# A change to a kernel

A Trainium2 kernel in Tile. Each change is traced through the code before it is run; then its result is given, and at the end why.

## The inputs

From the reference program:

~~~python
D_MODEL = 2048
BATCH = 1
SEQ = 512
DEPTH = 1
CHUNK = 64
LEFT_CHUNKS = 8
BAND = LEFT_CHUNKS + 1
D_MIX = D_MODEL
D_ATTN = D_MIX // 2
D_CONV = D_MIX - D_ATTN
HEAD_DIM = 64
N_HEADS = D_ATTN // HEAD_DIM
REL_CLIP = 256
N_REL = 2 * REL_CLIP + 1
CONV_WIDTH = 3
D_IN_PROJ = 3 * D_ATTN + 3 * D_CONV
N_GROUPS = 4
EXPERTS_PER_GROUP = 8
N_EXPERTS = N_GROUPS * EXPERTS_PER_GROUP
TOP_K_INNER = 2
D_EXPERT = 512
MOE_BLOCK = 128
EPS = 1e-6
NEG_INF = -1e30
kernel_name = "hymba_chunk_attn_shortconv_hiermoe"
_drawn_inputs = setup_inputs
def setup_inputs(seed: int = 0) -> dict:
    key = jax.random.key(seed)
    ks = jax.random.split(key, 18)
    f32 = jnp.float32
    nrm = lambda k, shape, sc: (jax.random.normal(k, shape, f32) * sc).astype(f32)
    return {
        "x": nrm(ks[0], (BATCH, SEQ, D_MODEL), 1.0),
        "norm1": 1.0 + nrm(ks[1], (DEPTH, D_MODEL), 0.02),
        "w_in": nrm(ks[2], (DEPTH, D_MODEL, D_IN_PROJ), D_MODEL ** -0.5),
        "rel_bias": nrm(ks[3], (DEPTH, N_HEADS, N_REL), 0.1),
        "conv_w": nrm(ks[4], (DEPTH, CONV_WIDTH, D_CONV), CONV_WIDTH ** -0.5),
        "g_out_attn": 1.0 + nrm(ks[5], (DEPTH, D_ATTN), 0.02),
        "g_out_conv": 1.0 + nrm(ks[6], (DEPTH, D_CONV), 0.02),
        "w_out": nrm(ks[7], (DEPTH, D_MIX, D_MODEL), D_MIX ** -0.5),
        "norm2": 1.0 + nrm(ks[8], (DEPTH, D_MODEL), 0.02),
        "w_router_group": nrm(ks[9], (DEPTH, D_MODEL, N_GROUPS), D_MODEL ** -0.5),
        "b_router_group": nrm(ks[10], (DEPTH, N_GROUPS), 0.01),
        "w_router_expert": nrm(ks[11], (DEPTH, D_MODEL, N_EXPERTS), D_MODEL ** -0.5),
        "b_router_expert": nrm(ks[12], (DEPTH, N_EXPERTS), 0.01),
        "w_gate": nrm(ks[13], (DEPTH, N_EXPERTS, D_MODEL, D_EXPERT), D_MODEL ** -0.5),
        "w_up": nrm(ks[14], (DEPTH, N_EXPERTS, D_MODEL, D_EXPERT), D_MODEL ** -0.5),
        "w_down": nrm(ks[15], (DEPTH, N_EXPERTS, D_EXPERT, D_MODEL), D_EXPERT ** -0.5),
        "norm_final": 1.0 + nrm(ks[16], (D_MODEL,), 0.02),
    }
def setup_inputs(seed=0):
    import zlib
    import numpy as np
    out = dict(_drawn_inputs(seed))
    spreads = {}
    factors = {'g_out_attn': 2.93,
     'g_out_conv': 3.88,
     'norm2': 2.875,
     'b_router_group': 6.654,
     'b_router_expert': 7.548,
     'norm_final': 2.907}
    for name, (base, spread) in spreads.items():
        noise = np.random.default_rng([zlib.crc32(name.encode()), seed]).standard_normal(out[name].shape)
        drawn = base * np.exp(spread * noise) if base else spread * noise
        out[name] = __import__('jax').numpy.asarray(drawn.astype(out[name].dtype))
    for name, factor in factors.items():
        out[name] = (out[name] * factor).astype(out[name].dtype)
    return out
~~~

## The kernel

This version passes the check below. Parts that the changes do not touch are left out, as marked.

~~~python
from contextlib import ExitStack
import numpy as np
import concourse.bass as bass
import concourse.tile as tile
from concourse import mybir
from concourse._compat import with_exitstack
from concourse.masks import make_identity
F32 = mybir.dt.float32
F32R = mybir.dt.float32r
BF = mybir.dt.bfloat16
I32 = mybir.dt.int32
AF = mybir.ActivationFunctionType
ALU = mybir.AluOpType
AX = mybir.AxisListType
PSUM = bass.MemoryType.PSUM
P = 128
S = 512
D = 2048
KT = D // P
NT = S // P
H = 16
DH = 64
NE = 32
NG = 4
EG = 8
SLOT = 64
# ... lines 27 to 37 stand in the diff
for _k, _w in _COLS:
    _OFF[_k] = (_n, _n + _w)
# ... lines 40 to 46 stand in the diff
        kw = dict(name=name, bufs=bufs, reuse_waits="tile", side=side)
        if space is not None:
            kw["space"] = space
        return stack.enter_context(tc.tile_pool(**kw))
    cs = pool(ctx, "cs")
    sm = cs.tile([P, NSM], F32, name="sm")
    def smc(k):
        a, b = _OFF[k]
        return sm[:, a:b]
    ident = cs.tile([P, P], F32, name="ident")
# ... lines 57 to 66 left out
    def rsqrt(dst, src, scale, w):
        nc.vector.tensor_scalar(dst, src, scale, EPS, ALU.mult, ALU.add)
        nc.gpsimd.tensor_tensor(dst, dst, mhalf[:, 0:w], ALU.pow)
    p3p = pool(ctx, "p3p")
# ... lines 71 to 87 left out
    def hT(a, kt):
# ... lines 89 to 116 left out
    g1 = smc("g1")
# ... lines 118 to 143 left out
    fill = []
    def run_fill(n):
        for _ in range(min(n, len(fill))):
# ... lines 147 to 149 left out
    def proj_v(b):
        ps = [pp.tile([P, S], F32, name="pp", tag="pp") for _ in range(NT)]
        for c in range(4):
# ... lines 153 to 155 left out
            for hf in range(2):
                w = split_w(raw[:, 2 * hf:2 * hf + 2, :], [P, 2, S])
                for j in range(2):
                    kt = 4 * c + 2 * hf + j
# ... lines 160 to 167 left out
    def proj_t(hb, nfill=None):
        ps = [pp.tile([P, S], F32, name="pp", tag="pp") for _ in range(2)]
        raws = [load_w(wt[hb, c], [P, 8, 256]) for c in range(2)]
        ws = [split_w(raws[0][:, 0:4, :], [P, 4, 256])]
        for s4 in range(4):
# ... lines 173 to 176 left out
            for j in range(4):
                kt = 4 * s4 + j
# ... lines 179 to 209 left out
    def attn_tr(pt, i, par):
        n = P * (i + 1)
        tp = psT.tile([P, S], F32, name="pst", tag="pst")
# ... lines 213 to 227 left out
    def attention(g, L1, R1, R2):
        seq = []
        for c in range(2):
# ... lines 231 to 236 left out
            for i in range(NT):
                for par in range(2):
                    box = []
                    hh = 2 * c + par
# ... lines 241 to 250 left out
    for g in range(4):
        L1, R1, R2 = [], [], []
        ps = proj_t(g, FR)
# ... lines 254 to 263 left out
        ps = proj_t(4 + g, FR)
        drain_fill()
        for c in range(2):
            tmp = ap.tile([P, S], F32, name="tmp", tag="tmp", bufs=2)
            nc.vector.tensor_tensor(tmp, ps[c], rstdB, ALU.mult)
            for par in range(2):
                lo, hi = 64 * par, 64 * par + 64
                r1 = ap.tile([P, S], F32R, name="R1", tag="R1", bufs=4)
# ... lines 272 to 279 left out
    cw = smc("cw").rearrange("p (c w) -> p c w", c=8)
    for hb in range(4):
        us, ys = [], []
        ps = proj_t(8 + hb, FR)
# ... lines 284 to 287 left out
        ps = proj_t(12 + hb, FR)
# ... lines 289 to 300 left out
        ps = proj_t(16 + hb)
# ... lines 302 to 316 left out
    X = xp.tile([P, NT, D], F32, name="X")
    bt = pool(ctx, "bt")
# ... lines 319 to 322 left out
        nc.vector.tensor_tensor(wrr, wrr, smc("g2").unsqueeze(2).to_broadcast([P, KT, 64]), ALU.mult)
# ... lines 324 to 329 left out
    for pl, mm, nm in ((mcp, mC, "mC"), (map_, mA, "mA")):
        for c in (3, 2, 1, 0):
            mm[c] = (pl.tile([P, 2, S], F32R, name=f"{nm}h{c}"), pl.tile([P, 2, S], F32R, name=f"{nm}l{c}"))
    gout = smc("gout")
# ... lines 334 to 356 left out
    def out_half(db, k, m, tail=None):
        ps = [psP.tile([P, S], F32, name="po", tag="po") for _ in range(NT)]
        raws = [load_w(wo[db, 2 * k + c], [P, 4, S]) for c in range(2)]
        ws = [split_w(raws[0][:, 0:2, :], [P, 2, S])]
# ... lines 361 to 364 left out
        def add(t):
# ... lines 366 to 389 left out
    chunks = {}
# ... lines 391 to 410 left out
        chunks.setdefault(e, []).extend(load_e(s) for s in srcs[lo:hi])
    def sumsq(db, t):
        junk = bt.tile([P, S], F32, name="junk", tag="junk", bufs=1)
        nc.scalar.activation(junk, X[:, t, S * db:S * db + S], AF.Square, accum_out=ssq2[:, t, db:db + 1])
    for db in range(3):
# ... lines 416 to 419 left out
        for q in range(4):
            kt = 4 * db + q
# ... lines 422 to 424 left out
            xt = bt.tile([P, S], F32, name="x1T", tag="x1T", bufs=2)
# ... lines 426 to 432 left out
    ACC = accp.tile([P, NT, D], F32, name="ACC")
# ... lines 434 to 450 left out
        xts[t] = bt.tile([P, 4, P], F32, name="x1T", tag="x1T", bufs=2)
        nc.vector.tensor_copy(xts[t][:, 0:2, :], tr[:, 0:2, :])
        nc.scalar.copy(xts[t][:, 2:4, :], tr[:, 2:4, :])
    def first_max(m, src, n):
# ... lines 455 to 458 left out
        nc.vector.tensor_reduce(v, o, AX.X, ALU.max)
        return o, v
    def route(t):
        nc.tensor.matmul(lps[:, t, :], lgT[:, P * t:P * t + P], ident[0:64, 0:64], start=True, stop=False)
# ... lines 463 to 465 left out
        nc.vector.scalar_tensor_tensor(l, lps[:, t, 0:36], rs2[:, t:t + 1], smc("rb"), ALU.mult, ALU.add)
        o, v = first_max(mm[0][:, t:t + 1], l[:, 0:4], 4)
        nc.vector.tensor_scalar(o, o, v, OUT, ALU.is_lt, ALU.mult)
        em = rp.tile([P, 2, NE], F32, name="em", tag="em", bufs=2)
        nc.vector.tensor_tensor(em[:, 0, :].rearrange("p (g e) -> p g e", g=4),
                                l[:, 4:36].rearrange("p (g e) -> p g e", g=4),
                                o.unsqueeze(2).to_broadcast([P, 4, 8]), ALU.add)
        o1, o2 = OHk[0][:, t, :], OHk[1][:, t, :]
        o, v = first_max(mm[1][:, t:t + 1], em[:, 0, :], NE)
        nc.vector.tensor_scalar(o1, o, v, None, ALU.is_equal)
        nc.vector.scalar_tensor_tensor(em[:, 1, :], o1, OUT, em[:, 0, :], ALU.mult, ALU.add)
        o, v = first_max(mm[2][:, t:t + 1], em[:, 1, :], NE)
        nc.vector.tensor_scalar(o2, o, v, None, ALU.is_equal)
        nc.vector.tensor_tensor(OH[:, t, :], o1, o2, ALU.add)
# ... lines 480 to 488 left out
    er1 = pool(ctx, "er1", side="right")
    er2 = pool(ctx, "er2", side="right")
    prefetch(0, 10, 12)
    prefetch(1, 0, 3)
    wk = pool(ctx, "wk")
    rstack = ExitStack()
    rtp = pool(rstack, "rtp")
    psPs.close()
    psX = pool(ctx, "psX", space=PSUM)
    if "lg" in dbg:
        nc.sync.dma_start(dbg["lg"], lg)
    def rt(shape, name, dt=F32, keep=False):
# ... lines 501 to 511 stand in the diff
    RK, wtok = RW[:, :, 0, :], RW[:, :, 1, :]
    Sm = wk.tile([P, NT, 2 * SLOT], F32, name="Sm", tag="Sm", bufs=2)
    xg = wk.tile([P, KT, 2 * SLOT], F32, name="xg", tag="xg", bufs=2)
    def first_gather(pss, k0, t):
        for i, ps in enumerate(pss):
            for q in range(4):
                kt = k0 + 4 * i + q
                nc.tensor.matmul(ps[:, q, :], X[:, t, P * kt:P * kt + P], Sm[:, t, :],
                                 start=t == 0 and q == 0, stop=t == NT - 1 and q == 3)
            if t == NT - 1:
                kt = k0 + 4 * i
                nc.vector.tensor_tensor(xg[:, kt:kt + 4, :], ps,
                                        g2b[:, kt:kt + 4].unsqueeze(2).to_broadcast([P, 4, P]), ALU.mult)
    with tc.manual_schedule(engines={mybir.EngineType.PE}):
        xps = [psX.tile([P, 4, P], F32, name="xps", tag="gx", bufs=3) for _ in range(2)]
        def rank(t):
# ... lines 528 to 530 left out
            nc.vector.scalar_tensor_tensor(RK[:, t, :], rkp[:, t, :], 1.0, OH[:, t, :], ALU.add, ALU.mult)
            return nc.vector.tensor_tensor(Sm[:, t, :].rearrange("p (e s) -> p e s", e=2),
                                    iota1.unsqueeze(1).to_broadcast([P, 2, SLOT]),
                                    RK[:, t, 0:2].unsqueeze(2).to_broadcast([P, 2, SLOT]), ALU.is_equal)
# ... lines 535 to 543 left out
    def gather_units(Sm, w):
        xg = wk.tile([P, KT, w], F32, name="xg", tag="xg", bufs=2)
        box = []
        def unit(kt):
            if kt % 4 == 0:
                box.append(psX.tile([P, 4, w], F32, name="xps", tag="gx", bufs=3))
            ps = box[-1]
            for t in range(NT):
                nc.tensor.matmul(ps[:, kt % 4, :], X[:, t, P * kt:P * kt + P], Sm[:, t, :],
                                 start=t == 0, stop=t == NT - 1)
            if kt % 4 == 3:
                nc.vector.tensor_tensor(xg[:, kt - 3:kt + 1, :], ps,
                                        g2b[:, kt - 3:kt + 1].unsqueeze(2).to_broadcast([P, 4, w]), ALU.mult)
        return xg, [lambda kt=kt: unit(kt) for kt in range(KT)]
    todo = []
# ... lines 559 to 659 stand in the diff
            nc.tensor.transpose(tp[:, P * t:P * t + P], Sm[:, t, :], ident)
        ST = bt.tile([w, S], F32R, name="ST", tag="x1T", bufs=2)
        nc.vector.tensor_copy(ST, tp)
        return ST
    def comb(ST, Yh, Yl, w, t, db, base):
        sl = slice(S * db, S * db + S)
        cb = psM.tile([P, S], F32, name="cb", tag="cb", bufs=3)
        nc.tensor.matmul(cb, ST[:, P * t:P * t + P], Yh[0:w, sl], start=True, stop=False)
        nc.tensor.matmul(cb, ST[:, P * t:P * t + P], Yl[0:w, sl], start=False, stop=True)
        nc.vector.tensor_tensor(ACC[:, t, sl], base[:, t, sl], cb, ALU.add)
    def comb_units(Sm, Yh, Yl, w, base):
        box = []
        us = [lambda: box.append(slot_t(Sm, w))]
        for db in range(4):
            for t in range(NT):
                us.append(lambda t=t, db=db: comb(box[0], Yh, Yl, w, t, db, base))
        return us
    eidx, cap = smc("eidx"), smc("cap")
    NV = NE + len(HEAVY)
    MT = rt([64, 2, NE], "MT")
    nc.gpsimd.memset(MT, 0.0)
    perm = rt([P, NE], "perm", keep=True)
    npos = rt([P, NE], "npos", keep=True)
    xe = rt([P, NE], "xe", keep=True)
    xtot = rt([P, 1], "xtot", keep=True)
# ... lines 685 to 693 stand in the diff
        cntp = psL.tile([P, NE], F32, name="cntp", tag="lg")
        for t in range(NT):
            nc.tensor.matmul(cntp, onesb, OH[:, t, :], start=t == 0, stop=t == NT - 1)
        cnt, key, cmp = (rt([P, NE], n) for n in ("cnt", "key", "cmp"))
        keyc, rankc = rt([P, 1], "keyc"), rt([P, 1], "rankc")
        cntc = rt([P, 1], "cntc")
        nc.vector.tensor_copy(cnt, cntp)
        nc.vector.scalar_tensor_tensor(key, cnt, 32.0, smc("rev"), ALU.mult, ALU.add)
        nc.vector.tensor_tensor(cmp, key, esel, ALU.mult)
        nc.vector.tensor_reduce(keyc, cmp, AX.X, ALU.add)
        nc.vector.tensor_scalar(cmp, key, keyc, None, ALU.is_gt)
        nc.vector.tensor_reduce(rankc, cmp, AX.X, ALU.add)
        for k in range(2):
            q = slice(NE * k, NE * k + NE)
            nc.vector.tensor_scalar(MT[q, k, :], eidx[q], rankc[q], None, ALU.is_equal)
        nc.vector.tensor_tensor(cnt, cnt, esel, ALU.mult)
        nc.vector.tensor_reduce(cntc, cnt, AX.X, ALU.add)
        return cntc
    def by_tokens():
        tp = psR.tile([64, S], F32, name="rwt", tag="tr")
        for t in range(NT):
            nc.tensor.transpose(tp[:, P * t:P * t + P], RW[:, t, :, :].rearrange("p k e -> p (k e)"), ident)
        T = rt([64, S], "RWT")
        nc.scalar.copy(T, tp)
        return T
    def by_place(cntc, T):
        pl = psL.tile([P, NT + 1, 2, NE], F32, name="pl", tag="lg")
        for k, col in enumerate((smc("ecol"), cntc)):
            nc.tensor.matmul(pl[:, NT, k, :], col[0:NE].to_broadcast([NE, P]), MT[0:NE, 0, :], start=True, stop=True)
        for t in range(NT):
            nc.tensor.matmul(pl[:, t, :, :], T[:, P * t:P * t + P], MT, start=True, stop=True)
        nc.vector.tensor_copy(ctl[:, 0:NE], pl[0:1, NT, 0, :])
        nc.vector.tensor_copy(RWv, pl[:, 0:NT])
        nc.vector.tensor_copy(perm, pl[:, NT, 0, :])
        nc.vector.tensor_copy(npos, pl[:, NT, 1, :])
    def weights():
        gs = rt([P, NT], "gs")
        gd = rt([P, NT, 4], "gd")
        w1 = rt([P, NT], "w1")
        w2 = rt([P, NT], "w2")
        nc.vector.tensor_tensor(gd, lg[:, :, 0:4], mm[0].unsqueeze(2).to_broadcast([P, NT, 4]), ALU.subtract)
# ... lines 735 to 742 left out
        for k, wgt in enumerate((w1, w2)):
            r = rt([P, NT, 2, NE], f"rhs{k}")
            nc.vector.tensor_tensor(r[:, :, 0, :], OHk[k], wgt.unsqueeze(2).to_broadcast([P, NT, NE]), ALU.mult)
            nc.vector.tensor_tensor(r[:, :, 1, :], OHk[k], rs2.unsqueeze(2).to_broadcast([P, NT, NE]), ALU.mult)
            rhs.append(r)
        nc.vector.tensor_tensor(wtok, rhs[0][:, :, 0, :], rhs[1][:, :, 0, :], ALU.add)
        return rhs
    def slots(rhs):
        wt_ = psR.tile([64, P], F32, name="wt", tag="tr")
        for k in range(2):
            tmp = rt([P, NT, NE], f"rt{k}")
            rr = rt([P, NT], f"rr{k}")
            nc.vector.tensor_tensor(tmp, OHk[k], RK, ALU.mult)
            nc.vector.tensor_reduce(rr, tmp, AX.X, ALU.add)
            rm = rtp.tile([P, NT, 2, SLOT], F32, name="rm", tag="rm", bufs=1)
            for d in range(2):
                nc.vector.tensor_tensor(rm[:, :, d, :], iota1.unsqueeze(1).to_broadcast([P, NT, SLOT]),
                                        rr.unsqueeze(2).to_broadcast([P, NT, SLOT]), ALU.is_equal)
# ... lines 761 to 763 left out
        WT = rt([64, P], "WT")
        nc.scalar.copy(WT, wt_)
        return WT
    def slots_by_place(WT):
        wp = psR.tile([P, 2, NE], F32, name="wp", tag="tr")
        nc.tensor.matmul(wp, WT, MT, start=True, stop=True)
        nc.vector.tensor_copy(WRv[:, :, 0:NE], wp)
    box = {}
    def first(c):
        if c in (2, 4):
            ps = psX.tile([P, 4, P], F32, name="xps", tag="gx", bufs=3)
# ... lines 775 to 780 left out
            box["T"] = by_tokens()
        if c == 4:
            by_place(box["cntc"], box["T"])
        if c == 5:
            box["WT"] = slots(box["rhs"])
# ... lines 786 to 792 stand in the diff
    yp = pool(ctx, "yp")
    def sq3(ap2, a):
        return ap2.rearrange("p (a b) -> p a b", a=a)
    def pick(dst, m, row, sc, a):
        nc.vector.tensor_tensor(sc, m, row.unsqueeze(1).to_broadcast([P, a, NE]), ALU.mult)
# ... lines 798 to 807 stand in the diff
        nc.vector.tensor_tensor(npos, npos, cap, ALU.subtract)
        nc.vector.tensor_tensor(ta, npos.unsqueeze(2).to_broadcast([P, NE, 8]),
                                smc("thr").unsqueeze(1).to_broadcast([P, NE, 8]), ALU.is_gt)
# ... lines 811 to 819 stand in the diff
            nc.vector.tensor_tensor(rm[:, :, d, :], iota1.unsqueeze(1).to_broadcast([P, NT, SLOT]),
                                    rkcol.to_broadcast([P, NT, SLOT]), ALU.is_equal)
        lp = psM.tile([P, 2], F32, name="mp", tag="cb", bufs=3)
        for t in range(NT):
            nc.tensor.matmul(lp, rm[:, t, :, :], vals[:, t, :], start=t == 0, stop=t == NT - 1)
        nc.vector.tensor_copy(dst, lp)
    def ytile():
        Yh = yp.tile([P, D], F32R, name="Yh", tag="Yh", bufs=1)
        Yl = yp.tile([P, D], F32R, name="Yl", tag="Yl", bufs=1)
        return Yh, Yl
    def overflow_tables():
        nonlocal ovt
        ovt = bt.tile([P, 4, NT * NOV], F32, name="ovt", tag="ovt", bufs=1)
        RKo, Wo = (sq3(ovt[:, k, :], NT) for k in range(2))
        ta = yp.tile([P, D], F32, name="ta", tag="Yh", bufs=1)
        tb = yp.tile([P, D], F32, name="tb", tag="Yl", bufs=1)
# ... lines 836 to 839 left out
        nc.vector.tensor_tensor(cmp, eidx.unsqueeze(1).to_broadcast([P, NE, NE]),
                                eidx.unsqueeze(2).to_broadcast([P, NE, NE]), ALU.is_lt)
        pick(st, cmp, xe, cmp, NE)
        oi = eidx[:, 0:NOV].unsqueeze(2).to_broadcast([P, NOV, NE])
        nc.vector.tensor_tensor(df, oi, st.unsqueeze(1).to_broadcast([P, NOV, NE]), ALU.subtract)
        nc.vector.tensor_tensor(EO, df, xe.unsqueeze(1).to_broadcast([P, NOV, NE]), ALU.is_lt)
        nc.vector.tensor_scalar(ge, df, 0.0, None, ALU.is_ge)
        nc.vector.tensor_tensor(EO, EO, ge, ALU.mult)
        nc.vector.scalar_tensor_tensor(df, df, float(SLOT), cap.unsqueeze(1).to_broadcast([P, NOV, NE]),
                                       ALU.mult, ALU.add)
        nc.vector.tensor_tensor(df, df, EO, ALU.mult)
        nc.vector.tensor_reduce(ob, df, AX.X, ALU.add)
        pick(eo, EO, perm, df, NOV)
        nc.vector.tensor_copy(ovi, eo[0:1, :])
        for t in range(NT):
            pick(RKo[:, t, :], EO, RWv[:, t, 0, :], mo, NOV)
            nc.vector.tensor_tensor(RKo[:, t, :], RKo[:, t, :], ob, ALU.subtract)
            pick(Wo[:, t, :], EO, RWv[:, t, 1, :], mo, NOV)
    def overflow_block():
# ... lines 859 to 865 stand in the diff
        nc.vector.tensor_copy(rhs_o[:, :, 0:1], Wo[:, :, 0:1])
        nc.vector.tensor_copy(rhs_o[:, :, 1:2], rs2.unsqueeze(2))
# ... lines 868 to 878 stand in the diff
            nc.vector.tensor_copy(tmp[:, :, 0:NOV - 1], arr[:, :, 1:NOV])
            nc.vector.tensor_copy(arr[:, :, 0:NOV - 1], tmp[:, :, 0:NOV - 1])
        tmpi = wk.tile([1, NOV], I32, name="shi", tag="shi", bufs=1)
        nc.vector.tensor_copy(tmpi[:, 0:NOV - 1], ovi[:, 1:NOV])
        nc.vector.tensor_copy(ovi[:, 0:NOV - 1], tmpi[:, 0:NOV - 1])
    def overflow():
        nblk = nc.values_load(ctl[0:1, NE:NE + 1], min_val=0, max_val=NOV - 1,
                              skip_runtime_bounds_check_because="1024 picks fill at most 15 further blocks of 64")
        with tc.If(nblk > 0):
            overflow_tables()
            with tc.For_i(0, nblk):
                overflow_block()
# ... lines 891 to 902 stand in the diff
        used[0] += n
        while nload[0] < 12 * len(loads):
            m = nload[0]
            if used[0] < m + 1 - (15 if m < 24 else 14 if m < 35 else RING):
                break
            i, c = m // 12, m % 12
            pos = loads[i]
            if pos < 2:
                e = slice(pos, pos + 1)
            else:
                if i not in regs:
                    regs[i] = nc.sync.value_load(ctl[0:1, pos:pos + 1], min_val=0, max_val=NE - 1)
                e = bass.ds(regs[i], 1)
            src = wgu[e, c] if c < 8 else wd[e, c - 8]
            chunks.setdefault(pos, []).append(load_e(src.rearrange("o p f -> (o p) f")))
# ... lines 918 to 1025 stand in the diff
    x = g["x"][0]
    A = {}
    A["xr"] = x.reshape(NT, P, D).transpose(1, 0, 2)
    A["xT"] = x.T.reshape(KT, P, S).transpose(1, 0, 2)
    def col(v):
        return v.reshape(-1, P).T
    rb = np.concatenate([g["b_router_group"][0], g["b_router_expert"][0]])
    cst = {
# ... lines 1034 to 1039 stand in the diff
        "desc": np.broadcast_to(np.arange(32, 0, -1, dtype=f), (P, 32)),
# ... lines 1041 to 1054 stand in the diff
    rel = np.concatenate([g["rel_bias"][0], np.full((H, 1), NEG, f)], axis=1)
    A["b3"] = rel[:, idx].reshape(8, 2, P, S).transpose(0, 2, 1, 3)
    w = g["w_in"][0]
    A["wv"] = w[:, 2048:3072].reshape(4, 4, P, 2, S).transpose(3, 0, 2, 1, 4)
    wt = np.concatenate([w[:, 0:1024], w[:, 1024:2048], w[:, 5120:6144], w[:, 4096:5120], w[:, 3072:4096]], axis=1)
    A["wt"] = wt.reshape(2, 8, P, 20, 256).transpose(3, 0, 2, 1, 4)
    A["wo"] = g["w_out"][0].reshape(4, 4, P, 4, S).transpose(3, 0, 2, 1, 4)
    gu = np.stack([g["w_gate"][0], g["w_up"][0]], axis=2)
# ... lines 1063 to 1069 stand in the diff
    from concourse.bass_utils import run_bass_kernel_spmd as _run
    A = _layout(inputs)
    nc = _bacc.Bacc("TRN2", target_bir_lowering=False, num_devices=1)
    arrays, args = {}, []
    for name in _INS:
        a = A[name]
        arrays[f"in_{name}_dram"] = a
        args.append(nc.dram_tensor(f"in_{name}_dram", a.shape, mybir.dt.from_np(a.dtype), kind="ExternalInput").ap())
    args.append(nc.dram_tensor("out_0_dram", (P, NT, D), F32, kind="ExternalOutput").ap())
    with _tile.TileContext(nc) as tc:
        tile_hymba_moe_layer(tc, *args)
    r = _run(nc, [arrays], core_ids=[0])
    o = np.asarray(r.results[0]["out_0_dram"])
    return np.ascontiguousarray(o.transpose(1, 0, 2)).reshape(1, S, D)
~~~

## The check

Each version is built for the chip and then run in the instruction-level simulator with its race detector on. The run must end, and the outputs must be finite and agree with the reference within bounds. A version can fail by a data race, a semaphore race, a deadlock, NaN or inf, wrong values, a read of memory that it has not written, or a refusal by the build. The simulator fills memory that was never written with NaN and refuses most reads of bytes that still belong to an earlier tile. Tile gives a tile its slot at its first write; tiles of one tag take their slots in the order in which the code first writes them, while other ready work may be reordered; a deadlock over slots is found when the kernel is built.

## Change 1, to the kernel above

~~~diff
--- before.py
+++ after.py
@@ -27,11 +27,11 @@
 NOV = 16
 RING = 11
 HEAVY = (2, 3)
-LIGHT = 20
+LIGHT = 22
 EPS = 1e-6
 NEG = -1e30
 OUT = -1e30
-_COLS = [("g1", 16), ("gout", 16), ("g2", 16), ("cw", 24), ("rb", 36),
+_COLS = [("g1", 16), ("gout", 16), ("g2", 16), ("nf", 16), ("cw", 24), ("rb", 36),
          ("iota1", 64), ("desc", 32), ("ecol", 1), ("eidx", 32), ("thr", 8), ("rev", 32), ("cap", 32)]
 _OFF = {}
 _n = 0
@@ -40,7 +40,7 @@
     _n += _w
 NSM = _n
 @with_exitstack
-def tile_hymba_moe_layer(ctx, tc, xr, xT, smalls, wr, nf, b3, wv, wt, wo, wgu, wd, out, dbg=None):
+def tile_hymba_moe_layer(ctx, tc, xr, xT, smalls, wr, b3, wv, wt, wo, wgu, wd, out, dbg=None):
     nc = tc.nc
     dbg = dbg or {}
     def pool(stack, name, bufs=1, space=None, side="left"):
@@ -501,11 +501,12 @@
         return (wk if keep else rtp).tile(shape, dt, name=name)
     iota1 = smc("iota1")
     g2b = smc("g2")
-    def select(rkcols, n, w=SLOT):
-        Sm = wk.tile([P, NT, n * w], F32, name="Sm", tag="Sm", bufs=2)
-        nc.vector.tensor_tensor(Sm.rearrange("p t (e s) -> p t e s", e=n),
-                                iota1[:, 0:w].unsqueeze(1).unsqueeze(1).to_broadcast([P, NT, n, w]),
-                                rkcols.unsqueeze(3).to_broadcast([P, NT, n, w]), ALU.is_equal)
+    def select(blocks, col):
+        n = sum(w for w, _, _ in blocks)
+        Sm = wk.tile([P, NT, n], F32, name="Sm", tag="Sm", bufs=2)
+        for w, o, c in blocks:
+            nc.vector.tensor_tensor(Sm[:, :, o:o + w], iota1[:, 0:w].unsqueeze(1).to_broadcast([P, NT, w]),
+                                    col(c).to_broadcast([P, NT, w]), ALU.is_equal)
         return Sm
     rkp = psL.tile([P, NT, NE], F32, name="rkp", tag="lg")
     RW = rt([P, NT, 2, NE], "RW", keep=True)
@@ -559,101 +560,65 @@
     def run(n):
         for _ in range(min(n, len(todo))):
             todo.pop(0)()
-    def gate_up(xg, offs, ch, nf_, pre=None):
-        pss = [psX.tile([P, S], F32, name="gu", tag="gx", bufs=3) for _ in offs]
+    def gate_up(xg, blocks, ch, fill, pre=None):
+        pss = [psX.tile([P, S], F32, name="gu", tag="gx", bufs=3) for _ in blocks]
         for c in range(8):
             w = ch[c].rearrange("p (j g f) -> p j g f", j=2, g=2)
             if pre is not None:
                 pre(c)
-            for j in range(2):
-                kt = 2 * c + j
-                for o, ps in zip(offs, pss):
+            for (n, o, _), ps in zip(blocks, pss):
+                for j in range(2):
                     for g in range(2):
-                        nc.tensor.matmul(ps[64 * g:64 * g + 64, :], xg[:, kt, o:o + SLOT], w[:, j, g, :],
-                                         start=kt == 0, stop=kt == KT - 1)
-            run(nf_ if isinstance(nf_, int) else nf_[c])
+                        r = 64 * g if n == SLOT else 64 * j + 32 * g
+                        q = 2 * c + j if n == SLOT else c
+                        nc.tensor.matmul(ps[r:r + n, :], xg[:, 2 * c + j, o:o + n], w[:, j, g, :],
+                                         start=q == 0, stop=q == (KT - 1 if n == SLOT else 7))
+            run(fill if isinstance(fill, int) else fill[c])
         return pss
-    def act1(ps, rcol):
-        sg = bt.tile([SLOT, S], F32, name="sg", tag="junk", bufs=1)
-        a = bt.tile([SLOT, S], F32, name="a", tag="r1", bufs=1)
-        nc.scalar.activation(sg, ps[0:64, :], AF.Silu, scale=rcol[0:64])
-        nc.vector.scalar_tensor_tensor(a, ps[64:128, :], rcol[64:128], sg, ALU.mult, ALU.mult)
+    def act1(n, ps, rcol):
+        sg = bt.tile([n, S], F32, name="sg", tag="junk", bufs=1)
+        if n == SLOT:
+            a = bt.tile([SLOT, S], F32, name="a", tag="r1", bufs=1)
+            nc.scalar.activation(sg, ps[0:64, :], AF.Silu, scale=rcol[0:64])
+            nc.vector.scalar_tensor_tensor(a, ps[64:128, :], rcol[64:128], sg, ALU.mult, ALU.mult)
+            return a
+        g2 = bt.tile([SLOT, S], F32, name="g2t", tag="x1T", bufs=2)
+        a = g2[0:32, :]
+        nc.scalar.copy(g2, ps[64:128, :])
+        nc.vector.tensor_tensor(sg, ps[0:32, :], g2[0:32, :], ALU.add)
+        nc.scalar.activation(sg, sg, AF.Silu, scale=rcol[0:32])
+        nc.vector.tensor_tensor(a, ps[32:64, :], g2[32:64, :], ALU.add)
+        nc.vector.scalar_tensor_tensor(a, a, rcol[0:32], sg, ALU.mult, ALU.mult)
         return a
-    def act2(a):
-        tp = psM.tile([P, 4, SLOT], F32, name="mp", tag="cb", bufs=3)
+    def act2(n, a):
+        tp = psM.tile([P, 4, n], F32, name="mp", tag="cb", bufs=3)
         for f in range(4):
-            nc.tensor.transpose(tp[:, f, :], a[:, P * f:P * f + P], ident[0:64, 0:64])
-        aT = wk.tile([P, 4, SLOT], F32, name="aT", tag="aT", bufs=2)
+            nc.tensor.transpose(tp[:, f, :], a[:, P * f:P * f + P], ident[0:n, 0:n])
+        aT = wk.tile([P, 4, n], F32, name="aT", tag="aT", bufs=2)
         nc.scalar.copy(aT, tp)
         return aT
-    def down(halves, ch, Yh, Yl, nf_, post=None):
+    def down(parts, ch, Yh, Yl, mid):
+        ws = [ch[8 + db].rearrange("p (f c) -> p f c", f=4) for db in range(4)]
+        def block(n, r0, aT, wc, db):
+            k = P // n
+            ps = psX.tile([P, 256], F32, name="dn", tag="dn", bufs=2)
+            for f in range(4):
+                for q in range(k):
+                    nc.tensor.matmul(ps[n * q:n * q + n, :], aT[:, f, :],
+                                     ws[db + q // 2][:, f, 256 * (q % 2):256 * (q % 2) + 256],
+                                     start=f == 0, stop=f == 3)
+            for q in range(k):
+                c0 = 512 * db + 256 * q
+                src, wq = ps[n * q:n * q + n, :], wc[n * q:n * q + n]
+                nc.scalar.activation(Yh[r0:r0 + n, c0:c0 + 256], src, AF.Copy, scale=wq)
+                nc.vector.scalar_tensor_tensor(Yl[r0:r0 + n, c0:c0 + 256], src, wq,
+                                               Yh[r0:r0 + n, c0:c0 + 256].bitcast(F32), ALU.mult, ALU.subtract)
         for db in range(4):
-            w = ch[8 + db].rearrange("p (f c) -> p f c", f=4)
-            for aT, wcol, r0 in halves:
-                ps = psX.tile([P, 256], F32, name="dn", tag="dn", bufs=2)
-                for f in range(4):
-                    for hh in range(2):
-                        nc.tensor.matmul(ps[64 * hh:64 * hh + 64, :], aT[:, f, :], w[:, f, 256 * hh:256 * hh + 256],
-                                         start=f == 0, stop=f == 3)
-                for hh in range(2):
-                    c0 = 512 * db + 256 * hh
-                    src = ps[64 * hh:64 * hh + 64, :]
-                    wc = wcol[64 * hh:64 * hh + 64]
-                    nc.scalar.activation(Yh[r0:r0 + 64, c0:c0 + 256], src, AF.Copy, scale=wc)
-                    nc.vector.scalar_tensor_tensor(Yl[r0:r0 + 64, c0:c0 + 256], src, wc,
-                                                   Yh[r0:r0 + 64, c0:c0 + 256].bitcast(F32), ALU.mult, ALU.subtract)
-            if post is not None:
-                post(db)
-            run(nf_)
-    def gate_up_light(xg, o, ch, nf_, pre=None):
-        ps = psX.tile([P, S], F32, name="gu", tag="gx", bufs=3)
-        for c in range(8):
-            w = ch[c].rearrange("p (j g f) -> p j g f", j=2, g=2)
-            if pre is not None:
-                pre(c)
-            for j in range(2):
-                for g in range(2):
-                    r = 64 * j + 32 * g
-                    nc.tensor.matmul(ps[r:r + 32, :], xg[:, 2 * c + j, o:o + 32], w[:, j, g, :],
-                                     start=c == 0, stop=c == 7)
-            run(nf_)
-        return ps
-    def act_light(ps, rcol):
-        g2 = bt.tile([SLOT, S], F32, name="g2t", tag="x1T", bufs=2)
-        sg = bt.tile([32, S], F32, name="sg", tag="junk", bufs=1)
-        a = bt.tile([32, S], F32, name="a", tag="r1", bufs=1)
-        nc.scalar.copy(g2, ps[64:128, :])
-        nc.vector.tensor_tensor(sg, ps[0:32, :], g2[0:32, :], ALU.add)
-        nc.vector.tensor_tensor(a, ps[32:64, :], g2[32:64, :], ALU.add)
-        nc.scalar.activation(sg, sg, AF.Silu, scale=rcol[0:32])
-        nc.vector.scalar_tensor_tensor(a, a, rcol[0:32], sg, ALU.mult, ALU.mult)
-        tp = psM.tile([P, 4, 32], F32, name="mp", tag="cb", bufs=3)
-        run(2)
-        for f in range(4):
-            nc.tensor.transpose(tp[:, f, :], a[:, P * f:P * f + P], ident[0:32, 0:32])
-        aT = wk.tile([P, 4, 32], F32, name="aTl", tag="aT", bufs=2)
-        nc.scalar.copy(aT, tp)
-        run(1)
-        return aT
-    def down_light(aT, ch, w32, Yh, Yl, r0, nf_, post=None):
-        for dp in range(2):
-            ps = psX.tile([P, 256], F32, name="dn", tag="dn", bufs=2)
-            ws = [ch[8 + 2 * dp + b].rearrange("p (f c) -> p f c", f=4) for b in range(2)]
-            for f in range(4):
-                for k in range(4):
-                    nc.tensor.matmul(ps[32 * k:32 * k + 32, :], aT[:, f, :],
-                                     ws[k // 2][:, f, 256 * (k % 2):256 * (k % 2) + 256],
-                                     start=f == 0, stop=f == 3)
-            for k in range(4):
-                c0 = 1024 * dp + 256 * k
-                src, wc = ps[32 * k:32 * k + 32, :], w32[32 * k:32 * k + 32]
-                nc.scalar.activation(Yh[r0:r0 + 32, c0:c0 + 256], src, AF.Copy, scale=wc)
-                nc.vector.scalar_tensor_tensor(Yl[r0:r0 + 32, c0:c0 + 256], src, wc,
-                                               Yh[r0:r0 + 32, c0:c0 + 256].bitcast(F32), ALU.mult, ALU.subtract)
-            if post is not None:
-                post(2 * dp)
-                post(2 * dp + 1)
-            run(nf_)
+            if db == 2:
+                run(mid)
+            for p in parts:
+                if p[0] == SLOT or db % 2:
+                    block(*p, db if p[0] == SLOT else db - 1)
     def slot_t(Sm, w):
         tp = psM.tile([w, S], F32, name="mp", tag="cb", bufs=3)
         for t in range(NT):
@@ -685,9 +650,9 @@
     ctl = rt([1, NE + 1], "ctl", I32, keep=True)
     ovi = rt([1, NOV], "ovi", I32, keep=True)
     RWv = rt([P, NT, 2, NE], "RWv", keep=True)
-    RKh = rt([P, NT, len(HEAVY), 2], "RKh", keep=True)
+    RKh = rt([P, NT, len(HEAVY)], "RKh", keep=True)
     WRv = rt([P, 2, NV], "WRv", keep=True)
-    W32 = rt([P, NE - LIGHT], "W32", keep=True)
+    W32 = rt([P, NV - LIGHT], "W32", keep=True)
     Wh = rt([P, NT, len(HEAVY), 2], "Wh", keep=True)
     ovt = None
     def counts():
@@ -786,7 +751,7 @@
         if c == 7:
             slots_by_place(box["WT"])
     with tc.manual_schedule(engines={mybir.EngineType.PE}), tc.issue_after(sel_end.ins):
-        ps_first, = gate_up(xg, (0,), chunks[0], 0, first)
+        ps_first, = gate_up(xg, [(SLOT, 0, 0)], chunks[0], 0, first)
     rstack.close()
     psB.close()
     psM = pool(ctx, "psM", space=PSUM, side="right")
@@ -798,10 +763,9 @@
         nc.vector.tensor_reduce(dst, sc, AX.X, ALU.add)
     def order():
         for k in range(4):
-            nc.vector.tensor_copy(W32[32 * k:32 * k + 32, :], WRv[0:32, 0, LIGHT:NE])
+            nc.vector.tensor_copy(W32[32 * k:32 * k + 32, 0:NE - LIGHT], WRv[0:32, 0, LIGHT:NE])
         for j, h in enumerate(HEAVY):
-            nc.vector.tensor_copy(RKh[:, :, j, 0:1], RWv[:, :, 0, h:h + 1])
-            nc.vector.tensor_scalar(RKh[:, :, j, 1:2], RWv[:, :, 0, h:h + 1], -float(SLOT), None, ALU.add)
+            nc.vector.tensor_scalar(RKh[:, :, j:j + 1], RWv[:, :, 0, h:h + 1], -float(SLOT), None, ALU.add)
             nc.vector.tensor_copy(Wh[:, :, j, 0:1], RWv[:, :, 1, h:h + 1])
             nc.vector.tensor_copy(Wh[:, :, j, 1:2], rs2.unsqueeze(2))
         ta = yp.tile([P, NE, 8], F32, name="ta", tag="Yl", bufs=1)
@@ -811,9 +775,10 @@
         nc.vector.tensor_reduce(xe, ta, AX.X, ALU.add)
         nc.vector.tensor_reduce(xtot, xe, AX.X, ALU.add)
         nc.vector.tensor_copy(ctl[:, NE:NE + 1], xtot[0:1, :])
-    def order_heavy():
-        for j, h in enumerate(HEAVY):
-            slot_values(WRv[:, :, NE + j], RKh[:, :, j, 1:2], Wh[:, :, j, :])
+    def order_heavy(j):
+        slot_values(WRv[:, :, NE + j], RKh[:, :, j:j + 1], Wh[:, :, j, :])
+        for k in range(4):
+            nc.vector.tensor_copy(W32[32 * k:32 * k + 32, NE - LIGHT + j:NE - LIGHT + j + 1], WRv[0:32, 0, NE + j:NE + j + 1])
     def slot_values(dst, rkcol, vals):
         rm = bt.tile([P, NT, 2, SLOT], F32, name="rm", tag="r1", bufs=1)
         for d in range(2):
@@ -859,7 +824,7 @@
         e = nc.sync.value_load(ovi[0:1, 0:1], min_val=0, max_val=NE - 1)
         RKo, Wo, tmp = (sq3(ovt[:, k, :], NT) for k in range(3))
         rhs_o = sq3(ovt[:, 3, 0:2 * NT], NT)
-        So = select(RKo[:, :, 0:1], 1)
+        So = select([(SLOT, 0, 0)], lambda c: RKo[:, :, 0:1])
         xo, us = gather_units(So, SLOT)
         for u in us:
             u()
@@ -868,11 +833,11 @@
         wro = wk.tile([P, 2], F32, name="wro", tag="wro", bufs=1)
         slot_values(wro, RKo[:, :, 0:1], rhs_o)
         ch = [load_e(wgu[bass.ds(e, 1), c].rearrange("o p f -> (o p) f")) for c in range(8)]
-        ps, = gate_up(xo, (0,), ch, 0)
+        ps, = gate_up(xo, [(SLOT, 0, 0)], ch, 0)
         ch += [load_e(wd[bass.ds(e, 1), c].rearrange("o p f -> (o p) f")) for c in range(4)]
-        aT = act2(act1(ps, wro[:, 1:2]))
+        aT = act2(SLOT, act1(SLOT, ps, wro[:, 1:2]))
         Yh, Yl = ytile()
-        down([(aT, wro[:, 0:1], 0)], ch, Yh, Yl, 0)
+        down([(SLOT, 0, aT, wro[:, 0:1])], ch, Yh, Yl, 0)
         for u in comb_units(So, Yh, Yl, SLOT, ACC):
             u()
         for arr in (RKo, Wo):
@@ -891,12 +856,16 @@
             for t in range(NT):
                 for db in range(4):
                     sumsq_f(t, db)
+    def full(c, o):
+        return c, [(SLOT, o, c)]
+    def half(c, o):
+        return c, [(32, o, c)]
     mids = [i for i in range(2, LIGHT) if i not in HEAVY]
-    N = [tuple(mids[i:i + 2]) for i in range(0, len(mids), 2)]
-    Hv = [(h, NE + j) for j, h in enumerate(HEAVY)]
-    Q = [tuple(range(i, i + 4)) for i in range(LIGHT, NE, 4)]
-    units = [(0, 1), Q[0], Hv[0], Q[1], Hv[1], Q[2]] + N
-    loads = [c for u in units for c in u if c < NE]
+    N = [[full(mids[i], 0), full(mids[i + 1], SLOT)] for i in range(0, len(mids), 2)]
+    Hv = [[(h, [(SLOT, 0, h), (32, SLOT, NE + j)]), half(LIGHT + j, 96)] for j, h in enumerate(HEAVY)]
+    Q = [[half(c + k, 32 * k) for k in range(4)] for c in range(LIGHT + len(HEAVY), NE, 4)]
+    units = [[full(0, 0), full(1, SLOT)], Q[0], Hv[0], Hv[1]] + N[:-2] + [Q[1]] + N[-2:]
+    loads = [e for u in units for e, _ in u]
     regs = {}
     used = [0]
     def pump(n):
@@ -918,108 +887,153 @@
     nfb = None
     ssf = rt([P, NT, 4], "ssf", keep=True)
     rsf = rt([P, NT], "rsf", keep=True)
-    prev = None
-    def sumsq_f(t, db):
+    prev = []
+    tails = []
+    def sumsq_f(t, db, src=None):
         jnk = bt.tile([P, S], F32, name="jnk", tag="junk", bufs=1)
-        nc.scalar.activation(jnk, ACC[:, t, S * db:S * db + S], AF.Square, accum_out=ssf[:, t, db:db + 1])
-    def wcol(c):
-        return WRv[:, 0, c:c + 1]
+        nc.scalar.activation(jnk, ACC[:, t, S * db:S * db + S] if src is None else src, AF.Square, accum_out=ssf[:, t, db:db + 1])
     def rcol(c):
         return WRv[:, 1, c:c + 1]
-    def vcols(u):
-        if u[1] >= NE:
-            return RKh[:, :, u[1] - NE, :]
-        return RWv[:, :, 0, u[0]:u[-1] + 1:u[1] - u[0]]
+    def wcol(n, c):
+        return WRv[:, 0, c:c + 1] if n == SLOT else W32[:, c - LIGHT:c - LIGHT + 1]
+    def rkcol(c):
+        return RWv[:, :, 0, c:c + 1] if c < NE else RKh[:, :, c - NE:c - NE + 1]
     def rows(p):
-        n = len(units[p])
-        Sm = select(vcols(units[p]), n, P // n)
+        Sm = select([b for _, bl in units[p] for b in bl], rkcol)
         return (Sm,) + gather_units(Sm, P)
-    def late(p):
-        return p == 1 or units[p - 1][1] >= NE
     def gather_to(g, n):
         while len(g) > KT - n:
             g.pop(0)()
     def step(p):
-        nonlocal cur, prev, nfb
-        c0, c1 = units[p][:2]
+        nonlocal cur, prev
         Sm, xg, gu_ = cur
         cur = None
-        last, heavy = p == len(units) - 1, c1 >= NE
-        if prev is not None:
-            todo.extend(comb_units(*prev, 2 * SLOT, X if p == 1 else ACC))
-            prev = None
-        if p and not last and not late(p + 1):
+        todo.extend(prev)
+        if p == 1:
+            todo.extend([lambda j=j: order_heavy(j) for j in range(len(HEAVY))])
+        if p:
             cur = rows(p + 1)
             todo.extend([lambda g=cur[2], n=n: gather_to(g, n + 1) for n in range(KT)])
         Yh, Yl = ytile()
-        if p == 1:
-            order_heavy()
         def pre(c):
-            gather_to(gu_, min(KT, 2 * (c + c % 2) + 4) if late(p) else KT)
-        if len(units[p]) == 4:
-            for i, c in enumerate(units[p]):
-                ps = gate_up_light(xg, 32 * i, chunks[c], 1, pre)
-                pump(8)
-                aT = act_light(ps, rcol(c))
-                down_light(aT, chunks[c], W32[:, c - LIGHT:c - LIGHT + 1], Yh, Yl, 32 * i, 1)
-                pump(4)
-        elif heavy:
-            ps0, ps1 = gate_up(xg, (0, SLOT), chunks[c0], 2, pre)
-            pump(8)
-            run(1)
-            aTs = [act2(act1(ps, rcol(c))) for ps, c in ((ps0, c0), (ps1, c1))]
-            down([(aTs[0], wcol(c0), 0), (aTs[1], wcol(c1), SLOT)], chunks[c0], Yh, Yl, 0)
-            pump(4)
-        else:
+            gather_to(gu_, min(KT, 2 * (c + c % 2) + 4))
+        quad = len(units[p]) == 4
+        for i, (e, blocks) in enumerate(units[p]):
             if p == 0:
-                ps = ps_first
+                fill, gap, aft, mid = 0, 0, 0, 0
+            elif quad:
+                fill, gap, aft, mid = 1, 2 if i else 6, 1 if i else 2, 0
             else:
-                ps, = gate_up(xg, (0,), chunks[c0], (2, 2, 2, 2, 2, 2, 1, 1), pre)
-            pump(8)
-            if p:
-                run(5)
-                aT = act2(act1(ps, rcol(c0)))
-            else:
+                fill, gap, aft, mid = 1 if i else (2, 2, 2, 2, 2, 2, 1, 1), 2 if i else 4, 1, 1
+            if p == 0 and i == 0:
+                pss = [ps_first]
                 order()
                 cur = rows(1)
-                a = act1(ps, rcol(0))
-                gather_to(cur[2], 5)
-                aT = act2(a)
-            down([(aT, wcol(c0), 0)], chunks[c0], Yh, Yl, 1 if p else 0)
-            pump(4)
-            if last:
-                run(len(todo))
-                nfb = wk.tile([P, D], F32, name="nfb", tag="xg", bufs=2)
-                nc.scalar.dma_start(nfb, nf.to_broadcast([P, D]))
-                ST = slot_t(Sm, 2 * SLOT)
-            ps, = gate_up(xg, (SLOT,), chunks[c1], (1, 1, 1, 1, 1, 1, 1, 0) if p else 2)
+            else:
+                pss = gate_up(xg, blocks, chunks[e], fill, pre)
             pump(8)
-            run(len(todo))
-            a = act1(ps, rcol(c1))
+            acts = [act1(n, ps, rcol(c)) for (n, _, c), ps in zip(blocks, pss)]
             if p == 0:
-                gather_to(cur[2], 10)
-            aT = act2(a)
-            def finish(db):
-                for t in range(NT):
-                    comb(ST, Yh, Yl, 2 * SLOT, t, db, ACC)
-                    sumsq_f(t, db)
-            down([(aT, wcol(c1), SLOT)], chunks[c1], Yh, Yl, 0, finish if last else None)
+                gather_to(cur[2], 5 * i + 5)
+            if i == len(units[p]) - 1:
+                gap = max(gap, len(todo) - aft - mid)
+            run(gap)
+            aTs = [act2(n, a) for (n, _, _), a in zip(blocks, acts)]
+            run(aft)
+            down([(n, o, aT, wcol(n, c)) for (n, o, c), aT in zip(blocks, aTs)], chunks[e], Yh, Yl, mid)
             pump(4)
         run(len(todo))
-        if not last:
-            prev = (Sm, Yh, Yl)
+        prev = comb_units(Sm, Yh, Yl, 2 * SLOT, ACC if p else X)
+        prev.pop(0)()
+    def last_step(p):
+        Sm, xg, gu_ = cur
+        todo.extend(prev)
+        gather_to(gu_, KT)
+        def slot_t2(i):
+            tp = psM.tile([P, S], F32, name="mp", tag="cb", bufs=3)
+            for t in range(NT):
+                for r in (0, SLOT):
+                    nc.tensor.transpose(tp[r:r + SLOT, P * t:P * t + P], Sm[:, t, SLOT * i:SLOT * i + SLOT], ident)
+            ST = bt.tile([P, S], F32R, name="ST", tag="x1T", bufs=2)
+            nc.vector.tensor_copy(ST, tp)
+            return ST
+        def down1(db, aT, wc, ch, Y):
+            w = ch[8 + db].rearrange("p (f c) -> p f c", f=4)
+            ps = psX.tile([P, 256], F32, name="dn", tag="dn", bufs=2)
+            for f in range(4):
+                for hh in range(2):
+                    nc.tensor.matmul(ps[64 * hh:64 * hh + 64, :], aT[:, f, :], w[:, f, 256 * hh:256 * hh + 256],
+                                     start=f == 0, stop=f == 3)
+            for hh in range(2):
+                sl = slice(512 * db + 256 * hh, 512 * db + 256 * hh + 256)
+                src, wh = ps[64 * hh:64 * hh + 64, :], wc[64 * hh:64 * hh + 64]
+                nc.scalar.activation(Y[0:64, sl], src, AF.Copy, scale=wh)
+                nc.vector.scalar_tensor_tensor(Y[64:128, sl], src, wh, Y[0:64, sl].bitcast(F32),
+                                               ALU.mult, ALU.subtract)
+        def comb1(ST, Y, t, db):
+            sl = slice(S * db, S * db + S)
+            cb = psM.tile([P, S], F32, name="cb", tag="cb", bufs=3)
+            nc.tensor.matmul(cb, ST[:, P * t:P * t + P], Y[:, sl], start=True, stop=True)
+            nc.vector.tensor_tensor(ACC[:, t, sl], ACC[:, t, sl], cb, ALU.add)
+        def gain(q):
+            tp = psM.tile([P, S], F32, name="mp", tag="cb", bufs=3)
+            for k in range(4):
+                nc.tensor.transpose(tp[:, P * k:P * k + P], smc("nf")[:, 4 * q + k:4 * q + k + 1].to_broadcast([P, P]),
+                                    ident)
+            nc.scalar.copy(nfb[:, S * q:S * q + S], tp)
+        for i, (c, blocks) in enumerate(units[p]):
+            Y = yp.tile([P, D], F32R, name="Y", tag="YhYl"[2 * i:2 * i + 2], bufs=1)
+            if i:
+                STs = []
+                todo.insert(0, lambda: STs.append(slot_t2(1)))
+            ps, = gate_up(xg, blocks, chunks[c], (5, 4, 4, 4, 4, 0, 0, 0) if i else 2)
+            pump(8)
+            a = act1(SLOT, ps, rcol(c))
+            if i == 0:
+                ST = slot_t2(i)
+            run(len(todo) if i else 4)
+            aT = act2(SLOT, a)
+            if i == 0:
+                for db in range(4):
+                    run(1)
+                    down1(db, aT, wcol(SLOT, c), chunks[c], Y)
+                pump(4)
+                todo.extend([lambda q=q: gain(q) for q in range(4)])
+                todo.extend([lambda t=t, db=db, ST=ST, Y=Y: comb1(ST, Y, t, db) for db in range(4) for t in range(NT)])
+        ST = STs[0]
+        sl = slice(3 * S, D)
+        for db in range(4):
+            down1(db, aT, wcol(SLOT, c), chunks[c], Y)
+            if db == 2:
+                for t in range(NT):
+                    pl = psX if t < 3 else psM
+                    ps = pl.tile([P, S], F32, name="last", tag="gx" if t < 3 else "cb", bufs=3)
+                    nc.tensor.matmul(ps, ident, ACC[:, t, sl], start=True, stop=False)
+                    tails.append(ps)
+            if db:
+                for t in range(NT):
+                    comb1(ST, Y, t, db - 1)
+                    sumsq_f(t, db - 1)
+        for t in range(NT):
+            nc.tensor.matmul(tails[t], ST[:, P * t:P * t + P], Y[:, sl], start=False, stop=True)
+            sumsq_f(t, 3, tails[t])
     cur = (Sm, xg, [])
     for p in range(len(units)):
         if cur is None:
             cur = rows(p)
+        if p == len(units) - 1:
+            nfb = wk.tile([P, D], F32, name="nfb", tag="xg", bufs=2)
         with tc.manual_schedule(engines={mybir.EngineType.PE}):
-            step(p)
+            step(p) if p < len(units) - 1 else last_step(p)
     overflow()
-    nc.vector.tensor_reduce(rsf, ssf, AX.X, ALU.add)
-    rsqrt(rsf, rsf, 1.0 / D, NT)
     for t in range(NT):
-        nc.vector.scalar_tensor_tensor(ACC[:, t, :], ACC[:, t, :], rsf[:, t:t + 1], nfb, ALU.mult, ALU.mult)
-        nc.sync.dma_start(out[:, t, :], ACC[:, t, :])
+        nc.vector.tensor_reduce(rsf[:, t:t + 1], ssf[:, t, :], AX.X, ALU.add)
+        rsqrt(rsf[:, t:t + 1], rsf[:, t:t + 1], 1.0 / D, 1)
+        for db in range(4):
+            sl = slice(S * db, S * db + S)
+            nc.vector.scalar_tensor_tensor(ACC[:, t, sl], tails[t] if db == 3 else ACC[:, t, sl], rsf[:, t:t + 1],
+                                           nfb[:, sl], ALU.mult, ALU.mult)
+            nc.sync.dma_start(out[:, t, sl], ACC[:, t, sl])
 def _layout(inputs):
     f = np.float32
     g = {k: np.asarray(v) for k, v in inputs.items()}
@@ -1034,6 +1048,7 @@
         "g1": col(g["norm1"][0]),
         "gout": np.concatenate([col(g["g_out_attn"][0]), col(g["g_out_conv"][0])], axis=1),
         "g2": col(g["norm2"][0]),
+        "nf": col(g["norm_final"]),
         "cw": g["conv_w"][0].reshape(3, 8, P).transpose(2, 1, 0).reshape(P, 24),
         "rb": np.broadcast_to(rb, (P, 36)),
         "iota1": np.broadcast_to(np.arange(1, 65, dtype=f), (P, 64)),
@@ -1041,14 +1056,13 @@
         "ecol": np.arange(P, dtype=f).reshape(P, 1) % 32,
         "eidx": np.broadcast_to(np.arange(32, dtype=f), (P, 32)),
         "rev": np.broadcast_to(np.concatenate([[4e5, 2e5], np.arange(29, -1, -1)]).astype(f), (P, 32)),
-        "cap": np.broadcast_to(np.where(np.isin(np.arange(32), HEAVY), 128,
+        "cap": np.broadcast_to(np.where(np.isin(np.arange(32), HEAVY), 96,
                                         np.where(np.arange(32) >= LIGHT, 32, 64)).astype(f), (P, 32)),
         "thr": np.broadcast_to(np.arange(0, 512, 64, dtype=f), (P, 8)),
     }
     A["smalls"] = np.concatenate([cst[k] for k, _ in _COLS], axis=1)
     wr = np.concatenate([g["w_router_group"][0], g["w_router_expert"][0], np.zeros((D, 28), f)], axis=1)
     A["wr"] = wr.reshape(KT, P, 64).transpose(1, 0, 2)
-    A["nf"] = g["norm_final"].reshape(1, D)
     dist = 384 + np.arange(P)[:, None] - np.arange(S)[None, :]
     idx = np.clip(dist, -256, 256) + 256
     idx = np.where((np.arange(P)[:, None] < 64) & (np.arange(S)[None, :] >= 448), 513, idx)
@@ -1063,7 +1077,7 @@
     A["wgu"] = gu.reshape(NE, 8, 2, P, 2, 512).transpose(0, 1, 3, 2, 4, 5).reshape(NE, 8, P, 2048)
     A["wd"] = g["w_down"][0].reshape(NE, 4, P, 4, S).transpose(0, 3, 2, 1, 4).reshape(NE, 4, P, D)
     return {k: np.ascontiguousarray(v, dtype=v.dtype) for k, v in A.items()}
-_INS = ["xr", "xT", "smalls", "wr", "nf", "b3", "wv", "wt", "wo", "wgu", "wd"]
+_INS = ["xr", "xT", "smalls", "wr", "b3", "wv", "wt", "wo", "wgu", "wd"]
 def kernel(**inputs):
     import concourse.bacc as _bacc
     import concourse.tile as _tile
~~~

### Trace

1. The hunks in order.
- Constants: LIGHT 20→22; a 16-column "nf" block joins `smalls`; the `nf` argument goes.
- `select` takes blocks (width, offset, column); tag Sm.
- `gate_up`, `act1`, `act2`, `down` absorb the light variants; tags gx (3), dn (2), cb (3), x1T (2), junk, r1, aT (2).
- `RKh` loses a dimension; `W32` becomes [P, 12]; `order_heavy(j)` fills W32 columns 10 and 11.
- Overflow block: new call signatures.
- Units rebuilt: (0,1), Q0, Hv0, Hv1, seven pairs, Q1, two pairs.
- `step` rewritten; new `last_step` with `slot_t2`, `down1`, `comb1`, `gain`, and four PSUM `tails` (three gx, one cb).
- Final norm per t and db, reading `tails[t]` after `overflow()`.
- Host: "nf" column, heavy cap 96.

2. Unit coverage. mids = 4..21, 18 positions, 9 pairs. Q starts at 24 and 28. Hv0 holds position 2 (64 + 32 rows) and 22 at offset 96; Hv1 holds 3 and 23. All 32 positions load once, and cap 96/32/64 matches the widths. `wcol(32,c)` uses column c−22: 0..9 from `order`, 10..11 from `order_heavy`, which runs from `todo` at p=1, before Hv0 at p=2.

3. Accumulation in `gate_up`. For n=32, r = 64j+32g and q=c: four groups in four quadrants, each started at c=0. For n=64, rows 0:64 and 64:128 start at kt=0. The Trainium skill, "PSUM — Partial Sum Buffer", says a first matmul clears bits only on the quadrants it writes, so the groups are independent.

4. Fill count at p=1 and ring use. `todo` = 16 combs + 2 + 16 gathers = 34. Expert 0: 8 fills, gap 6, aft 2 gives exactly 16, so all combs reading the old Yh are written before the first `down` rewrites Yh (bufs=1). At p≥2 non-quad: 14 + 4 + 1 = 19 ≥ 16. For Q1: 16 again. `pump` comes after `down` for all four wd chunks, so `ws` needs chunks 8..11 at entry. After `pump(8)`, used = 12k+8 loads m ≤ 12k+18 with RING 11, which covers 12k+11. The ring's bufs in `load_e` are left out.

5. Tag x1T, two slots. `prev.pop(0)()` writes ST at the end of step p; it lives until the 16 combs. In Q0, `act1` writes g2 (expert 0) with 8 combs outstanding: ST + g2 = 2 slots. g2 ends at `act2`, before the next g2. In `last_step`: the previous ST finishes at fill 16 of expert 0, before `slot_t2(0)`, and `slot_t2(1)` makes 2 live tiles. The count fits.

6. `act1` light path operands. `tensor_tensor(a, ps[32:64], g2[32:64])` writes g2[0:32] after `sg` read it; one PSUM input, same start partitions, and disjoint in and out. The last op has a, rcol, sg all at partition 0. `rcol[0:32]` is valid for slots 1..32. In the heavy unit `act1(SLOT)` uses r1 and the second call uses x1T, so both results live together.

7. `slot_t2`: `transpose(tp[r:r+SLOT, ...], Sm[:, t, 64i:64i+64], ident)` at r=64 writes PSUM partitions 64:128. It is a column tile starting at 64, which the tile-position rule allows. Whether a transpose mode output may start there, the Trainium skill does not say; this is a possible refusal. `comb1` contracts ST (both halves equal) with Y high rows 0:64 and low rows 64:128, which sums correctly. `gain` transposes a zero-step broadcast; out[i,j] = nf[128(4q+k)+j], the right gain row.

8. Who holds which slots when `last_step` ends? `tails[0..2]` = `psX.tile(tag="gx", bufs=3)`, first written at db==2 by `matmul(ps, ident, ACC[:, t, sl], start=True)`. Both gate-up tiles have been read by `act1`, so the three slots are free then. All three gx slots are now taken. `tails[3]` takes one of three cb slots. Their last readers are the final `scalar_tensor_tensor(ACC[:, t, sl], tails[t] if db == 3 ...)`, written after `overflow()`.

9. Does `overflow()` need a gx slot? Inside `tc.If(nblk > 0)` and `tc.For_i`, `gather_units(So, SLOT)` runs `psX.tile([P, 4, w], tag="gx", bufs=3)` at kt=0, and `gate_up` asks for another. The first write of that tile needs a free gx slot. A slot frees only when a tail is released, that is after its final reader. That reader needs `rsf`, from `tensor_reduce(rsf, ssf)`, and `ssf` is rewritten by `sumsq_f(t, db)` at the end of the overflow branch. An If block is also scheduled as one unit that outside work cannot enter. So: overflow's gx write waits for a tail's release, the release waits for the final norm, and the final norm waits for the overflow branch. The branch is traced whether or not nblk is 0 at run time, so the cycle exists at build. Before the change, no gx tile was live across `overflow()`.

10. The other tags across the branch. xg: `nfb` holds one slot, the last xg is dead, so `xo` finds a slot. Yh/Yl: the `Y` tiles end at the tail matmuls, before `ta`/`tb`. gx is exhausted.

11. Values if the branch ran. Overflow `comb` adds into `ACC[:, t, 3S:D]`, while the final step reads `tails[t]` for db 3, dropping that contribution; the recomputed `ssf[:, t, 3]` also comes from ACC without the last expert. With heavy cap down to 96 overflow becomes likelier. This is a wrong-value fault, met only at run time.

12. Weighing. The gx cycle of step 9 is fixed by printed lines, holds on every schedule, and arises when slots are assigned at build. The transpose at partition 64 is a possible earlier refusal but rests on no stated rule. The value fault of step 11 comes later and depends on data. The expected outcome is a deadlock over the gx slots found when the kernel is built.

Verdict before the run: it deadlocks (chance of passing: 7 in 100).

### Result

The version deadlocked.

~~~text
DeadlockException: Deadlock detected!
Tile xps_12389 (needed by I-12328, BassTileConditionalBlock from kernel.py::852) is waiting for a slot of tag 'gx' of pool 'psX' (bufs=3); all of that tag's slots are held by last_12247, last_12249, last_12251.
If the tiles on a line above must be live at the same time, raise bufs= for their tag or give some of them another tag.
  line 1093, in kernel: with _tile.TileContext(nc) as tc:
~~~

## Trying a fix

Step 9 found it: last_12247, last_12249 and last_12251 are tails[0..2], holding all three gx slots until the norm after the conditional block, while xps_12389 inside needs one. The tails must end before overflow(); copying them into ACC also cures step 11's lost contribution.

~~~diff
--- before.py
+++ after.py
@@ -1018,4 +1018,5 @@
             nc.tensor.matmul(tails[t], ST[:, P * t:P * t + P], Y[:, sl], start=False, stop=True)
             sumsq_f(t, 3, tails[t])
+            nc.vector.tensor_copy(ACC[:, t, sl], tails[t])
     cur = (Sm, xg, [])
     for p in range(len(units)):
@@ -1032,5 +1033,5 @@
         for db in range(4):
             sl = slice(S * db, S * db + S)
-            nc.vector.scalar_tensor_tensor(ACC[:, t, sl], tails[t] if db == 3 else ACC[:, t, sl], rsf[:, t:t + 1],
+            nc.vector.scalar_tensor_tensor(ACC[:, t, sl], ACC[:, t, sl], rsf[:, t:t + 1],
                                            nfb[:, sl], ALU.mult, ALU.mult)
             nc.sync.dma_start(out[:, t, sl], ACC[:, t, sl])
~~~

Each tail now has its last reader before the conditional block, so all gx and cb slots are free inside it, and overflow adds to complete sums in ACC. The copies need no new tile; they wait for the identity matmuls that read the same ACC columns. The remaining risk is a second fault hidden by the deadlock, such as in the x1T slots or the half-width blocks, which looks small. Chance of passing: 84 in 100.

The patched version was refused by the build.

~~~text
DOES NOT COMPILE: (Matmult: I-11985)Source Kernel "kernel:"File "kernel.py",line 956 [INTERNAL_ERROR] [NCC_IBIR151] PSUM partition on transpose matrix multiplication outputs must be 0, got partition 64 instead!
[cut]
~~~

### A second try, on top of the first

The first try's cause is gone: the slots now schedule, and the build meets a refusal that the deadlock hid, the one step 7 held possible. NCC_IBIR151 wants a transposing Matmult to put its output at PSUM partition 0 and got 64. Line 956, counted from its hunk's start at 887, is the transpose in slot_t2, which change 1 added: r takes 0 and SLOT, so the second pass writes tp[64:128]. ST needs both halves, because comb1 contracts it with Y's high rows 0:64 and low rows 64:128. A plain matmul with ident as the moving operand gives the same copy, as route does with lgT, and down1 already writes plain products at partition 64. The other printed transposes, in slot_t, act2, gain and by_tokens, start their outputs at partition 0. The message is cut after its first stack lines.

~~~diff
--- before.py
+++ after.py
@@ -954,5 +954,6 @@
             for t in range(NT):
                 for r in (0, SLOT):
-                    nc.tensor.transpose(tp[r:r + SLOT, P * t:P * t + P], Sm[:, t, SLOT * i:SLOT * i + SLOT], ident)
+                    nc.tensor.matmul(tp[r:r + SLOT, P * t:P * t + P], Sm[:, t, SLOT * i:SLOT * i + SLOT], ident,
+                                     start=True, stop=True)
             ST = bt.tile([P, S], F32R, name="ST", tag="x1T", bufs=2)
             nc.vector.tensor_copy(ST, tp)
~~~

The instruction is no longer a transpose, so the partition rule does not apply. Each product is one 0 or 1 of Sm times 1 plus zeros, so ST is exact. Each group ends in its own matmul, so a later start in the same bank clears only bits that nothing needs. Shapes, slots and order stay. What remains is a further refusal that this one hid, for instance of gain's broadcast transposes, or a value fault not yet reached. Chance of passing: 86 in 100.

The patched version passed the check.

The run confirms that the schedule builds without the slot cycle, that the plain products at partition 64 are accepted and that values agree; the version was not run on a chip. It cures the deadlock and gives up the norm's direct read of the PSUM tails, for four copies into ACC. The same loop also ends `tails[3]`, which held one cb slot, before the block. Whether the overflow branch ran is not shown, so its values are unproven.

## Why change 1 failed

A tile keeps its slot until its last reader, and a conditional block is scheduled as one unit. A block that allocates from a tag whose slots are all held by tiles whose last readers must wait for the block can never start; here the norm reads the tails with `rsf`, which comes from the `ssf` that the block rewrites. Before the change no gx tile outlived the last step.

The second fault has its own rule, given by the refusal: a transposing matmul, here of float32, must put its output at PSUM partition 0, while the plain float32 matmuls of this kernel may start at 64. Before the change `slot_t` wrote all its rows from partition 0, and the products in `down` that started at partition 64 were plain ones.

On a chip. The build stops while the instructions are being ordered, so no program exists and nothing reaches a chip.

The trace in hindsight. Steps 8 and 9 decided the deadlock, and step 7 named the second fault as a possible refusal; step 12 rightly put the deadlock first, since the schedule stopped before the transpose was examined, but its remark that the refusal might come earlier did not hold: it came only once the schedule was built. The counts of step 4 hold: 34 units at p=1, 16 and 19 fills before `down`; its ring part rested on `load_e`, which is left out. The value fault of step 11 follows from printed lines, but no run isolated it. The patched version removes it, because the overflow sums and the final norm both work on ACC.

To carry over. When a change keeps pool tiles live past a `tc.If` or loop block, count the slots of their tag held at the block's entry against bufs, and check every tile of that tag that the block allocates, even if the branch may not be taken at run time. Check a transpose's output partition apart from that of a plain matmul: for a float32 transpose, as here, it must be 0.
